# Hybrid attention block with gated linear attention and PEER expert lookup

A Trainium2 kernel in Tile, and a series of changes to it. Each change is traced through the code, then its result is given.

The kernel handles 1024 tokens in two groups of 512: `prelude` runs norm, projections, gated linear attention, sliding-window attention and the query top-16, `select` turns the scores into expert indices and gates, and `gather_block` fetches expert rows by indirect DMA and combines them. The projections of `proj_T` and `proj_tok` take each float32 operand as two float32r parts and add three matmuls in PSUM. Results cross from `prelude` to `gather_block` through the DRAM tiles `h2d`, `x1d` and `gate2d`, and from `select` through `sm` tiles with five slots. PSUM pool `ps` serves the short-lived matmul tiles, and pool `pg` holds the longer-lived tiles of `gather_block`. Semaphores are generated from the tracked reads and writes of each tile, and a tile waits for a free slot of its tag.

## The inputs

The reference program's inputs, by name, type and shape:

~~~text
x: float32 [1, 1024, 1024]
c: float32 [1, 1024]
w_ada: float32 [1, 1024, 6144]
b_ada: float32 [1, 6144]
norm1_g: float32 [1, 1024]
norm2_g: float32 [1, 1024]
w_in: float32 [1, 1024, 2320]
w_gla_alpha: float32 [1, 16, 256]
b_gla_alpha: float32 [1, 256]
gla_norm_g: float32 [1, 512]
swa_sinks: float32 [1, 8]
swa_norm_g: float32 [1, 512]
w_out: float32 [1, 1024, 1024]
w_peer_q: float32 [1, 1024, 2048]
peer_keys_1: float32 [1, 128, 128]
peer_keys_2: float32 [1, 128, 128]
peer_u: float32 [1, 16384, 1024]
peer_v: float32 [1, 16384, 1024]
final_g: float32 [1024]
~~~

## The kernel

This version passes the check below.

~~~python
from contextlib import ExitStack
import concourse.bass as bass
import concourse.tile as tile
from concourse import mybir
from concourse._compat import with_exitstack
from concourse.masks import make_identity
F = mybir.dt.float32
R = mybir.dt.float32r
U32 = mybir.dt.uint32
U8 = mybir.dt.uint8
BF = mybir.dt.bfloat16
AF = mybir.ActivationFunctionType
AL = mybir.AluOpType
PSUM = bass.MemoryType.PSUM
DRAM = bass.MemoryType.DRAM
X = mybir.AxisListType.X
S = 1024
D = 1024
NB = S // 128
GT = 512
GB = GT // 128
NG = S // GT
LEVELS = (64, 32, 16, 8, 4, 2, 1)
NL = len(LEVELS) + 1
PAIRS = (0, 4, 1, 5, 2, 6, 3, 7)
LOW = -3.0e38
def bc(ap, shape):
    return ap.to_broadcast(list(shape))
@with_exitstack
def hymba_peer_kernel(ctx, tc, x, c, w_adaT, b_adaT, g1T, g2T, w_in, w_alpha, b_alphaT,
                      gcatT, sinks, w_out, w_q, keysT, peer_u, peer_v, final_g, c_bias, c_lvl, c_iota, out):
    nc = tc.nc
    V, A, PE, SP, GP = nc.vector, nc.scalar, nc.tensor, nc.sync, nc.gpsimd
    cp = ctx.enter_context(tc.tile_pool(name="cp", bufs=1))
    dp = ctx.enter_context(tc.tile_pool(name="dp", bufs=1, space=DRAM))
    gp = ctx.enter_context(tc.tile_pool(name="gp", bufs=6))
    sm = ctx.enter_context(tc.tile_pool(name="sm", bufs=2))
    ps = ctx.enter_context(tc.tile_pool(name="ps", bufs=3, space=PSUM))
    pg = ctx.enter_context(tc.tile_pool(name="pg", bufs=1, space=PSUM))
    def cst(name, shape, dt=F):
        return cp.tile(shape, dt, name=name, tag=name)
    def pst(name):
        return ps.tile([128, 512], F, name=name, tag="ps")
    ident = cst("ident", [128, 128])
    make_identity(nc, ident)
    mhalf = cst("mhalf", [128, 4])
    V.memset(mhalf, -0.5)
    x1d = [dp.tile([128, D], F, name=f"x1d{b}", tag=f"x1d{b}") for b in range(NB)]
    h2d = [dp.tile([8, 128, GT], F, name=f"h2d{g}", tag=f"h2d{g}") for g in range(NG)]
    badaT = cst("badaT", [128, 48])
    SP.dma_start(badaT, b_adaT)
    g1c = cst("g1c", [128, 8])
    SP.dma_start(g1c, g1T)
    g2c = cst("g2c", [128, 8])
    SP.dma_start(g2c, g2T)
    baT = cst("baT", [128, 2])
    SP.dma_start(baT, b_alphaT)
    gcat = cst("gcat", [128, 8])
    SP.dma_start(gcat, gcatT)
    sink = cst("sink", [128, 8])
    SP.dma_start(sink, sinks[0:1, :].to_broadcast([128, 8]))
    walpha = cst("walpha", [16, 256])
    SP.dma_start(walpha, w_alpha)
    modT = cst("modT", [128, 48])
    A1 = cst("A1", [128, 8])
    A2 = cst("A2", [128, 8])
    gate1 = cst("gate1", [128, D])
    gate2d = dp.tile([128, D], F, name="gate2d", tag="gate2d")
    def mod_part(cact, part):
        for j in range(part * 8, part * 8 + 8):
            t = w4t("wada")
            SP.dma_start(t, w_adaT[j])
            V.tensor_tensor_reduce(out=t, in0=t, in1=cact, scale=1.0, scalar=badaT[:, j:j + 1], op0=AL.mult, op1=AL.add,
                                   accum_out=modT[:, j:j + 1])
    def row_of(dst, part):
        rep = w4t("rep", [128, 8, 128])
        V.tensor_copy(rep, bc(modT[:, part * 8:part * 8 + 8].unsqueeze(2), [128, 8, 128]))
        for half in range(2):
            p = pst("row")
            for j in range(4):
                PE.matmul(p[:, j * 128:(j + 1) * 128], lhsT=rep[:, half * 4 + j], rhs=ident, start=True, stop=True)
            A.activation(dst[:, half * 512:half * 512 + 512], p, AF.Copy)
    kk = cst("kk", [128, 2, 128])
    bias = cst("bias", [128, 8, 256], BF)
    lvl = cst("lvl", [128, NL, 128], U8)
    iota = cst("iota", [128, 16])
    reset = cst("reset", [128, GT])
    state = cst("state", [128, 2, 128])
    wz = [cst(f"wz{i}", [128, 32 * 32 + 32]) for i in range(2)]
    def late_consts():
        t = w4t("lvlf", [128, NL, 128])
        SP.dma_start(t, c_lvl)
        V.tensor_copy(lvl, t)
        GP.dma_start(bias, c_bias)
        SP.dma_start(kk, keysT)
        SP.dma_start(iota, c_iota[0:1, :].to_broadcast([128, 16]))
        V.memset(reset, 1.0)
        V.memset(reset.rearrange("p (b t) -> p b t", t=128)[:, :, 0:1], 0.0)
        V.memset(state, 0.0)
        for t in wz:
            V.memset(t, 0.0)
    def w4t(name, shape=(128, D), dt=F):
        return w4.tile(list(shape), dt, name=name, tag="w4")
    def rstd_of(src, n, name):
        junk = w4t("junk")
        ss = sm.tile([128, 1], F, name=name + "s", tag="ss", bufs=6)
        A.activation(junk[:, :n], src, AF.Square, accum_out=ss)
        v = sm.tile([128, 1], F, name=name + "v", tag="sv", bufs=6)
        V.tensor_scalar(out=v, in0=ss, scalar1=1.0 / n, scalar2=1e-6, op0=AL.mult, op1=AL.add)
        r = sm.tile([128, 1], F, name=name + "r", tag="sr", bufs=6)
        GP.tensor_tensor(r, v, mhalf[:, 0:1], AL.pow)
        return r
    def split_w(src, kn, width, tag="w"):
        hl = wp.tile([128, 2, kn, width], R, name="whl", tag="whl", bufs=3)
        A.activation(hl[:, 0], src, AF.Copy)
        V.tensor_tensor(hl[:, 1], src, hl[:, 0], AL.subtract)
        return hl
    def load_chunk(w, ci):
        res = []
        for hk in range(2):
            raw = wp.tile([128, 4, 256], F, name="wraw", tag="wraw", bufs=2)
            SP.dma_start(raw, w[ci, hk])
            res.append(split_w(raw, 4, 256))
        return res
    def mm3(p, lh, rh, first, last):
        PE.matmul(p, lhsT=lh[0], rhs=rh[0], start=first, stop=False)
        PE.matmul(p, lhsT=lh[0], rhs=rh[1], start=False, stop=False)
        PE.matmul(p, lhsT=lh[1], rhs=rh[0], start=False, stop=last)
    def proj_T(ch, hT, mt, evac):
        p = pst("pT")
        for k in range(8):
            w = ch[k // 4]
            cs = slice(mt * 128, mt * 128 + 128)
            mm3(p, (w[:, 0, k % 4, cs], w[:, 1, k % 4, cs]), (hT[:, 0, k], hT[:, 1, k]), k == 0, k == 7)
        evac(p)
    def proj_tok(ch, hT, b, evac):
        p = pst("pK")
        for k in range(8):
            w = ch[k // 4]
            ts = slice(b * 128, b * 128 + 128)
            mm3(p[:, :256], (hT[:, 0, k, ts], hT[:, 1, k, ts]), (w[:, 0, k % 4], w[:, 1, k % 4]), k == 0, k == 7)
        evac(p[:, :256])
    def transpose_split(blocks, hT, k, mul, add=None, spill=None):
        p = pst("tr")
        for i, a in enumerate(blocks):
            PE.transpose(p[:, i * 128:(i + 1) * 128], a, ident)
        t = w2.tile([128, GT], F, name="trt", tag="w2")
        if add is None:
            V.tensor_scalar(out=t, in0=p, scalar1=mul, scalar2=None, op0=AL.mult)
        else:
            V.tensor_scalar(out=t, in0=p, scalar1=mul, scalar2=add, op0=AL.mult, op1=AL.add)
        A.activation(hT[:, 0, k], t, AF.Copy)
        V.tensor_tensor(hT[:, 1, k], t, hT[:, 0, k], AL.subtract)
        if spill is not None:
            SP.dma_start(spill, t)
    def prelude(g):
        t0 = g * GT
        xn = []
        for b in range(GB):
            xt = w4t("xt")
            SP.dma_start(xt, x[t0 + b * 128:t0 + b * 128 + 128, :])
            r = rstd_of(xt, D, "n1")
            V.tensor_scalar(out=xt, in0=xt, scalar1=r, scalar2=None, op0=AL.mult)
            xn.append(xt)
        if g == 0:
            cact = w4t("cact")
            SP.dma_start(cact, c[0:1, :].to_broadcast([128, D]))
            A.activation(cact, cact, AF.Silu)
            mod_part(cact, 1)
            mod_part(cact, 0)
            V.scalar_tensor_tensor(out=A1, in0=modT[:, 8:16], scalar=1.0, in1=g1c, op0=AL.add, op1=AL.mult)
        hT = hp.tile([128, 2, 8, GT], R, name="hT", tag="hT")
        for k in range(8):
            transpose_split([xn[b][:, k * 128:(k + 1) * 128] for b in range(GB)], hT, k, A1[:, k:k + 1], modT[:, k:k + 1])
        qg = w4t("qg", [128, 2, GT])
        kg = w4t("kg", [128, 2, GT])
        ks2 = hp.tile([128, 128 + GT], F, name="ks2", tag="ks2", bufs=2)
        vs2 = hp.tile([128, 1 + GB, 128], F, name="vs2", tag="vs2", bufs=2)
        if g:
            V.tensor_copy(ks2[:, :128], prev[0][:, GT:])
            V.tensor_copy(vs2[:, 0], prev[1][:, GB])
        prev[:] = [ks2, vs2]
        alr = hp.tile([16, GT], F, name="alr", tag="alr")
        for ci in (0, 1, 4):
            ch = load_chunk(w_in, ci)
            for mt in range(2):
                if ci == 0:
                    proj_T(ch, hT, mt, lambda p, mt=mt: A.activation(qg[:, mt], p, AF.Copy, scale=0.125))
                elif ci == 1:
                    proj_T(ch, hT, mt, lambda p, mt=mt: A.activation(kg[:, mt], p, AF.Copy))
                elif mt == 0:
                    proj_T(ch, hT, mt, lambda p: A.activation(ks2[:, 128:], p, AF.Copy))
                else:
                    proj_T(ch, hT, mt, lambda p: V.tensor_copy(alr, p[0:16, :]))
        if g == 0:
            late_consts()
        bcum = w4t("bcum", [128, 2, GT])
        for i in range(2):
            p = pst("z")
            PE.matmul(p, lhsT=walpha[:, i * 128:(i + 1) * 128], rhs=alr, start=True, stop=True)
            zm = w2.tile([128, GT], F, name="zm", tag="w2")
            V.tensor_scalar(out=zm, in0=p, scalar1=baT[:, i:i + 1], scalar2=0.0, op0=AL.add, op1=AL.min)
            za = w2.tile([128, GT], F, name="za", tag="w2")
            A.activation(za, p, AF.Abs, bias=baT[:, i:i + 1])
            A.activation(za, za, AF.Exp, scale=-1.0)
            A.activation(za, za, AF.Ln, bias=1.0)
            V.tensor_tensor(zm, zm, za, AL.subtract)
            V.tensor_tensor_scan(bcum[:, i], reset, zm, 0.0, AL.mult, AL.add)
        qs = [w4t(f"qs{i}", [128, 2, GT]) for i in range(2)]
        for ci in (2, 3):
            ch = load_chunk(w_in, ci)
            for mt in range(2):
                proj_T(ch, hT, mt, lambda p, mt=mt: A.activation(qs[ci - 2][:, mt], p, AF.Copy, scale=0.125))
        vg = [w4t(f"vg{i}", [128, 2, 512]) for i in range(2)]
        rg = [w4t(f"rg{i}", [128, 2, 512]) for i in range(2)]
        for ci in (5, 6, 7, 8, 9):
            ch = load_chunk(w_in, ci)
            for b in range(GB):
                if ci == 5:
                    proj_tok(ch, hT, b, lambda p, b=b: A.activation(vs2[:, 1 + b], p[:, :128], AF.Copy))
                elif ci < 8:
                    proj_tok(ch, hT, b, lambda p, b=b: A.activation(vg[b // 2][:, b % 2, (ci - 6) * 256:(ci - 5) * 256], p, AF.Copy))
                else:
                    proj_tok(ch, hT, b, lambda p, b=b: A.activation(rg[b // 2][:, b % 2, (ci - 8) * 256:(ci - 7) * 256], p, AF.Silu))
        if g == 0:
            mod_part(cact, 2)
            mod_part(cact, 3)
            mod_part(cact, 4)
            mod_part(cact, 5)
            V.scalar_tensor_tensor(out=A2, in0=modT[:, 32:40], scalar=1.0, in1=g2c, op0=AL.add, op1=AL.mult)
            row_of(gate1, 2)
            t = w4t("g2row")
            row_of(t, 5)
            SP.dma_start(gate2d, t)
        ST = [w4t(f"ST{i}", [128, GB, 2, 128]) for i in range(2)]
        for i in range(2):
            V.memset(ST[i], 0.0)
        qf, kf, bf = (t.rearrange("p i t -> p (i t)") for t in (qg, kg, bcum))
        for li in range(NL):
            if li < len(LEVELS):
                m = LEVELS[li]
                e = w4t("e")
                ev, bv, qv, kv = (t.rearrange("p (s u) -> p s u", u=2 * m) for t in (e, bf, qf, kf))
                n = 2 * GT // (2 * m)
                ref = bc(bv[:, :, m - 1:m], [128, n, m])
                V.tensor_tensor(ev[:, :, m:], bv[:, :, m:], ref, AL.subtract)
                V.tensor_tensor(ev[:, :, :m], ref, bv[:, :, :m], AL.subtract)
                A.activation(e, e, AF.Exp, scale=1.0 / 16)
                V.tensor_tensor(ev[:, :, m:], ev[:, :, m:], qv[:, :, m:], AL.mult)
                V.tensor_tensor(ev[:, :, :m], ev[:, :, :m], kv[:, :, :m], AL.mult)
                ek = eq = e.rearrange("p (i t) -> p i t", i=2)
            else:
                ek, eq = kg, qg
            for bp in range(GB // 2):
                pp = [pst(f"lv{i}") for i in range(2)]
                for b in (2 * bp, 2 * bp + 1):
                    cols = slice(b * 128, b * 128 + 128)
                    for h in range(4):
                        rows = slice((h % 2) * 64, (h % 2) * 64 + 64)
                        o = (b % 2 * 2 + h // 2) * 128
                        PE.matmul(pp[h % 2][:, o:o + 128], lhsT=ek[rows, h // 2, cols], rhs=eq[rows, h // 2, cols], start=True, stop=True)
                for i in range(2):
                    V.copy_predicated(ST[i][:, 2 * bp:2 * bp + 2].rearrange("p b h t -> p (b h) t"), bc(lvl[:, li:li + 1, :], [128, 4, 128]),
                                      pp[i].rearrange("p (a t) -> p a t", t=128))
        eb = w4t("eb")
        A.activation(eb, bf, AF.Exp, scale=1.0 / 16)
        blast = bcum.rearrange("p i (b t) -> p (i b) t", t=128)[:, :, 127:128]
        dec = sm.tile([128, 2 * GB], F, name="dec", tag="dec")
        A.activation(dec.unsqueeze(2), blast, AF.Exp, scale=1.0 / 16)
        V.tensor_tensor(eb, eb, qf, AL.mult)
        kb = w4t("kb")
        V.tensor_tensor(kb.rearrange("p (b t) -> p b t", t=128), bc(blast, [128, 2 * GB, 128]),
                        bf.rearrange("p (b t) -> p b t", t=128), AL.subtract)
        A.activation(kb, kb, AF.Exp, scale=1.0 / 16)
        V.tensor_tensor(kb, kb, kf, AL.mult)
        eb = eb.rearrange("p (i t) -> p i t", i=2)
        kb = kb.rearrange("p (i t) -> p i t", i=2)
        for b in range(GB):
            cols = slice(b * 128, b * 128 + 128)
            po2 = [pst(f"po{i}") for i in range(2)]
            pos = [po2[h % 2][:, (h // 2) * 128:(h // 2) * 128 + 128] for h in range(4)]
            for h in range(4):
                rows = slice((h % 2) * 64, (h % 2) * 64 + 64)
                hc = slice(h * 128, h * 128 + 128)
                PE.matmul(pos[h], lhsT=ST[h % 2][:, b, h // 2], rhs=vg[b // 2][:, b % 2, hc], start=True, stop=False)
                PE.matmul(pos[h], lhsT=eb[rows, h // 2, cols], rhs=state[rows, h // 2], start=False, stop=True)
            pk = pst("pk")
            for i in range(2):
                PE.transpose(pk[:, i * 128:(i + 1) * 128], kb[:, i, cols], ident)
            kt = w2.tile([128, 256], F, name="kt", tag="w2")
            A.activation(kt, pk[:, :256], AF.Copy)
            pu = pst("pu")
            for h in range(4):
                PE.matmul(pu[(h % 2) * 64:(h % 2) * 64 + 64, (h // 2) * 128:(h // 2) * 128 + 128], lhsT=kt[:, h * 64:h * 64 + 64],
                          rhs=vg[b // 2][:, b % 2, h * 128:h * 128 + 128], start=True, stop=True)
            for i in range(2):
                V.scalar_tensor_tensor(out=state[:, i], in0=state[:, i], scalar=dec[:, i * GB + b:i * GB + b + 1],
                                       in1=pu[:, i * 128:(i + 1) * 128], op0=AL.mult, op1=AL.add)
            junk = w2.tile([128, 512], F, name="gj", tag="w2")
            ss = sm.tile([128, 4], F, name="gss", tag="gss")
            for h in range(4):
                A.activation(junk[:, h * 128:(h + 1) * 128], pos[h], AF.Square, accum_out=ss[:, h:h + 1])
            V.tensor_scalar(out=ss, in0=ss, scalar1=1.0 / 128, scalar2=1e-6, op0=AL.mult, op1=AL.add)
            rr = sm.tile([128, 4], F, name="grr", tag="grr")
            GP.tensor_tensor(rr, ss, mhalf, AL.pow)
            for h in range(4):
                hc = slice(h * 128, h * 128 + 128)
                gt = rg[b // 2][:, b % 2, hc]
                V.scalar_tensor_tensor(out=gt, in0=pos[h], scalar=rr[:, h:h + 1], in1=gt, op0=AL.mult, op1=AL.mult)
        cs_ = [w4t(f"cs{i}", [128, 2, 512]) for i in range(2)]
        for b in range(GB):
            blk = g * GB + b
            cols = slice(b * 128, b * 128 + 128)
            k0 = 128 if blk == 0 else 0
            W = 256 - k0
            po = pst("so")
            mx = sm.tile([128, 8], F, name="mx", tag="mx")
            sume = sm.tile([128, 8], F, name="sume", tag="sume")
            for hb in range(2):
                sc = w4t("sc", [128, 4, 256])
                pp = [pst(f"sp{v}") for v in range(2)]
                for u in range(2):
                    for v in range(2):
                        rows = slice(v * 64, v * 64 + 64)
                        PE.matmul(pp[v][:, u * 256:u * 256 + W], lhsT=qs[hb][rows, u, cols],
                                  rhs=ks2[rows, b * 128 + k0:b * 128 + 256], start=True, stop=True)
                for u in range(2):
                    for v in range(2):
                        h = hb * 4 + u * 2 + v
                        V.tensor_tensor_reduce(out=sc[:, u * 2 + v, :W], in0=pp[v][:, u * 256:u * 256 + W], in1=bias[:, h, k0:], scale=1.0,
                                               scalar=sink[:, h:h + 1], op0=AL.add, op1=AL.max, accum_out=mx[:, h:h + 1])
                hs = slice(hb * 4, hb * 4 + 4)
                nm = sm.tile([128, 4], F, name="nm", tag="nm")
                V.tensor_scalar(out=nm, in0=mx[:, hs], scalar1=-1.0, scalar2=None, op0=AL.mult)
                for u in range(4):
                    A.activation(sc[:, u, :W], sc[:, u, :W], AF.Exp, bias=nm[:, u:u + 1], accum_out=sume[:, hb * 4 + u:hb * 4 + u + 1])
                nk = W // 128
                pT = w4t("pT", [128, 8, 128])
                for u2 in range(2):
                    pp = pst("pp")
                    for u in range(2):
                        for kk_ in range(nk):
                            o = (u * nk + kk_) * 128
                            PE.transpose(pp[:, o:o + 128], sc[:, u2 * 2 + u, kk_ * 128:(kk_ + 1) * 128], ident)
                    A.activation(pT[:, u2 * 4:u2 * 4 + 2 * nk], pp[:, :256 * nk].rearrange("p (a t) -> p a t", t=128), AF.Copy)
                for u in range(4):
                    h = PAIRS[hb * 4 + u]
                    for kk_ in range(nk):
                        kvc = (h // 4) * 64
                        PE.matmul(po[:, h * 64:h * 64 + 64], lhsT=pT[:, (u // 2) * 4 + (u % 2) * nk + kk_],
                                  rhs=vs2[:, b + 2 - nk + kk_, kvc:kvc + 64], start=kk_ == 0, stop=kk_ == nk - 1)
            es = sm.tile([128, 8], F, name="es", tag="es")
            V.tensor_tensor(es, sink, mx, AL.subtract)
            A.activation(es, es, AF.Exp)
            V.tensor_tensor(es, es, sume, AL.add)
            V.reciprocal(es, es)
            ow = w2.tile([128, 512], F, name="ow", tag="w2")
            V.tensor_tensor(ow.rearrange("p (k j d) -> p j k d", k=2, j=4), po.rearrange("p (k j d) -> p j k d", k=2, j=4),
                            bc(es.rearrange("p (j k) -> p j k", k=2).unsqueeze(3), [128, 4, 2, 64]), AL.mult)
            r = rstd_of(ow, 512, "sw")
            V.tensor_scalar(out=cs_[b // 2][:, b % 2], in0=ow, scalar1=r, scalar2=None, op0=AL.mult)
        cT_ = hp.tile([128, 2, 8, GT], R, name="cT", tag="hT")
        for k in range(8):
            src = rg if k < 4 else cs_
            kc = slice(k % 4 * 128, k % 4 * 128 + 128)
            transpose_split([src[b // 2][:, b % 2, kc] for b in range(GB)], cT_, k, gcat[:, k:k + 1])
        ys = [w4t(f"y{b}") for b in range(GB)]
        for ci in range(4):
            ch = load_chunk(w_out, ci)
            cs = slice(ci * 256, ci * 256 + 256)
            for b in range(GB):
                proj_tok(ch, cT_, b, lambda p, b=b: V.tensor_tensor(ys[b][:, cs], p, gate1[:, cs], AL.mult))
        for b in range(GB):
            blk = g * GB + b
            xt = w4t("xr")
            SP.dma_start(xt, x[blk * 128:blk * 128 + 128, :])
            V.tensor_tensor(xt, xt, ys[b], AL.add)
            SP.dma_start(x1d[blk], xt)
            r = rstd_of(xt, D, "n2")
            V.tensor_scalar(out=ys[b], in0=xt, scalar1=r, scalar2=None, op0=AL.mult)
        h2T = hp.tile([128, 2, 8, GT], R, name="h2T", tag="hT")
        for k in range(8):
            transpose_split([ys[b][:, k * 128:(k + 1) * 128] for b in range(GB)], h2T, k, A2[:, k:k + 1], modT[:, 24 + k:25 + k], h2d[g][k])
        vt = w4t("vals", [128, GB, 8, 2, 16])
        it = w4t("idxs", [128, GB, 8, 2, 16], U32)
        vals = [vt[:, b] for b in range(GB)]
        idxs = [it[:, b] for b in range(GB)]
        for hd in range(8):
            ch = load_chunk(w_q, hd)
            qT = w4t("qT", [128, 2, GT])
            for mt in range(2):
                proj_T(ch, h2T, mt, lambda p, mt=mt: A.activation(qT[:, mt], p, AF.Copy))
            for b in range(GB):
                p = pst("sk")
                for a in range(2):
                    PE.matmul(p[:, a * 128:(a + 1) * 128], lhsT=qT[:, a, b * 128:(b + 1) * 128], rhs=kk[:, a], start=True, stop=True)
                s = w2.tile([128, 2, 128], F, name="s", tag="w2")
                A.activation(s, p[:, :256].rearrange("p (a n) -> p a n", a=2), AF.Copy)
                for a in range(2):
                    top16(s[:, a], vals[b][:, hd, a], idxs[b][:, hd, a], 128)
        return vals, idxs
    def top16(s, v, i, n):
        V.max(out=v[:, 0:8], in_=s)
        V.max_index(i[:, 0:8], v[:, 0:8], s)
        V.match_replace(out=s, in_to_replace=v[:, 0:8], in_values=s, imm_value=LOW)
        V.max(out=v[:, 8:16], in_=s)
        V.max_index(i[:, 8:16], v[:, 8:16], s)
    def select(vals, idxs):
        ci = sm.tile([128, 8, 16], U32, name="ci", tag="ci")
        sc = sm.tile([128, 8, 16], F, name="tsc", tag="tsc")
        for hb in range(2):
            cand = w4t("cand", [128, 4, 16, 16])
            hs = slice(hb * 4, hb * 4 + 4)
            V.tensor_tensor(cand, bc(vals[:, hs, 0].unsqueeze(3), [128, 4, 16, 16]), bc(vals[:, hs, 1].unsqueeze(2), [128, 4, 16, 16]), AL.add)
            for h in range(4):
                top16(cand[:, h].rearrange("p a b -> p (a b)"), sc[:, hb * 4 + h], ci[:, hb * 4 + h], 256)
        idf = sm.tile([128, 8, 2, 16], F, name="idf", tag="idf")
        V.tensor_copy(idf, idxs)
        half = sm.tile([128, 8, 16], U32, name="half", tag="half")
        halff = sm.tile([128, 8, 16], F, name="halff", tag="halff")
        ee = [sm.tile([128, 8, 16], F, name=f"e{a}", tag=f"e{a}") for a in range(2)]
        for a in range(2):
            if a == 0:
                V.tensor_scalar(out=half, in0=ci, scalar1=4, scalar2=None, op0=AL.logical_shift_right)
            else:
                V.tensor_scalar(out=half, in0=ci, scalar1=15, scalar2=None, op0=AL.bitwise_and)
            V.tensor_copy(halff, half)
            for hb in range(2):
                hs = slice(hb * 4, hb * 4 + 4)
                oh = w4t("oh", [128, 4, 16, 16])
                V.tensor_tensor(oh, bc(halff[:, hs].unsqueeze(3), [128, 4, 16, 16]),
                                bc(iota.unsqueeze(1).unsqueeze(1), [128, 4, 16, 16]), AL.is_equal)
                V.tensor_tensor(oh, oh, bc(idf[:, hs, a].unsqueeze(2), [128, 4, 16, 16]), AL.mult)
                V.tensor_reduce(out=ee[a][:, hs], in_=oh, axis=X, op=AL.add)
        ex = sm.tile([128, 128], F, name="ex", tag="ex")
        V.scalar_tensor_tensor(out=ex, in0=ee[0].rearrange("p h s -> p (h s)"), scalar=128.0, in1=ee[1].rearrange("p h s -> p (h s)"),
                               op0=AL.mult, op1=AL.add)
        exi = sm.tile([128, 128], U32, name="exi", tag="exi", bufs=GB + 1)
        V.tensor_copy(exi, ex)
        p = pst("ext")
        PE.transpose(p[:, :128], ex, ident)
        exT = sm.tile([128, 128], U32, name="exT", tag="exT", bufs=GB + 1)
        V.tensor_copy(exT, p[:, :128])
        gates = sm.tile([128, 8, 16], F, name="gates", tag="gates", bufs=GB + 1)
        V.tensor_tensor(gates, sc, bc(sc[:, :, 0:1], [128, 8, 16]), AL.subtract)
        A.activation(gates, gates, AF.Exp)
        gs = sm.tile([128, 8], F, name="gs", tag="gs")
        V.tensor_reduce(out=gs, in_=gates, axis=X, op=AL.add)
        V.reciprocal(gs, gs)
        V.tensor_tensor(gates, gates, bc(gs.unsqueeze(2), [128, 8, 16]), AL.mult)
        return exi, exT, gates.rearrange("p h s -> p (h s)")
    def gather_block(blk, sel):
        exi, exT, gates = sel
        g, b = divmod(blk, GB)
        h2 = gp.tile([128, 8, 128], F, name="h2l", tag="g")
        GP.dma_start(h2, h2d[g][:, :, b * 128:b * 128 + 128].rearrange("k p t -> p k t"))
        h2p = pg.tile([128, D], F, name="h2p", tag="h2p")
        for k in range(8):
            PE.transpose(h2p[:, k * 128:(k + 1) * 128], h2[:, k], ident)
        a = sm.tile([128, 128], F, name="acts", tag="acts")
        for j in range(128):
            u = gp.tile([128, D], F, name="u", tag="g")
            GP.indirect_dma_start(out=u, out_offset=None, in_=peer_u, in_offset=bass.IndirectOffsetOnAxis(ap=exi[:, j:j + 1], axis=0))
            V.tensor_tensor_reduce(out=u, in0=u, in1=h2p, scale=1.0, scalar=0.0, op0=AL.mult, op1=AL.add, accum_out=a[:, j:j + 1])
        w = sm.tile([128, 128], F, name="wts", tag="wts")
        A.activation(w, a, AF.Gelu)
        V.tensor_tensor(w, w, gates, AL.mult)
        p = pg.tile([128, 512], F, name="wT", tag="wT")
        PE.transpose(p[:, :128], w, ident)
        wT = sm.tile([128, 4, 4, 8], F, name="wTs", tag="wTs")
        A.activation(wT, p[:, :128].rearrange("p (q r t) -> p r q t", q=4, r=4), AF.Copy)
        po = pg.tile([128, D], F, name="peer", tag="peer")
        for r in range(4):
            w = wz[r % 2]
            V.tensor_copy(w[:, 31:31 + 1024].rearrange("p (q t z) -> p q t z", q=4, t=8)[:, :, :, 0], wT[:, r])
            for t in range(8):
                for q in range(4):
                    v = gp.tile([128, D], F, name="v", tag="g")
                    tok = q * 32 + r * 8 + t
                    lo = 31 + (q * 8 + t) * 32 - (r * 8 + t)
                    GP.indirect_dma_start(out=v, out_offset=None, in_=peer_v, in_offset=bass.IndirectOffsetOnAxis(ap=exT[:, tok:tok + 1], axis=0))
                    for hf in range(2):
                        PE.matmul(po[q * 32:q * 32 + 32, hf * 512:hf * 512 + 512], lhsT=w[:, lo:lo + 32], rhs=v[:, hf * 512:hf * 512 + 512],
                                  start=r + t == 0, stop=r == 3 and t == 7, skip_group_check=True)
        x1 = gp.tile([128, D], F, name="x1l", tag="g")
        GP.dma_start(x1, x1d[blk])
        y = gp.tile([128, D], F, name="yl", tag="g")
        GP.dma_start(y, gate2d)
        V.tensor_tensor(y, po, y, AL.mult)
        V.tensor_tensor(x1, x1, y, AL.add)
        ss = sm.tile([128, 1], F, name="fs", tag="fss")
        A.activation(y, x1, AF.Square, accum_out=ss)
        v_ = sm.tile([128, 1], F, name="fv", tag="fsv")
        V.tensor_scalar(out=v_, in0=ss, scalar1=1.0 / D, scalar2=1e-6, op0=AL.mult, op1=AL.add)
        r = sm.tile([128, 1], F, name="fr", tag="fsr")
        GP.tensor_tensor(r, v_, mhalf[:, 0:1], AL.pow)
        GP.dma_start(y, final_g[0:1, :].to_broadcast([128, D]))
        V.scalar_tensor_tensor(out=x1, in0=x1, scalar=r, in1=y, op0=AL.mult, op1=AL.mult)
        GP.dma_start(out[blk * 128:blk * 128 + 128, :], x1)
    with ExitStack() as pre:
        wp = pre.enter_context(tc.tile_pool(name="wp", bufs=2))
        hp = pre.enter_context(tc.tile_pool(name="hp", bufs=1))
        w4 = pre.enter_context(tc.tile_pool(name="w4", bufs=13))
        w2 = pre.enter_context(tc.tile_pool(name="w2", bufs=4))
        prev = []
        for g in range(NG):
            vals, idxs = prelude(g)
            sels = [select(vals[b], idxs[b]) for b in range(GB)]
            for b in range(GB):
                gather_block(g * GB + b, sels[b])
_INS = ['x', 'c', 'w_adaT', 'b_adaT', 'g1T', 'g2T', 'w_in', 'w_alpha', 'b_alphaT', 'gcatT', 'sinks',
        'w_out', 'w_q', 'keysT', 'peer_u', 'peer_v', 'final_g', 'c_bias', 'c_lvl', 'c_iota']
def layout(x, c, w_ada, b_ada, norm1_g, norm2_g, w_in, w_gla_alpha, b_gla_alpha, gla_norm_g, swa_sinks, swa_norm_g, w_out,
           w_peer_q, peer_keys_1, peer_keys_2, peer_u, peer_v, final_g):
    import numpy as np
    f32 = np.float32
    cols = lambda v: np.ascontiguousarray(v.reshape(-1, 128).T)
    wa = w_ada[0]
    w_adaT = np.ascontiguousarray(wa.T).reshape(48, 128, D)
    wi = w_in[0]
    o = np.cumsum([0, 256, 256, 512, 16, 512, 512, 128, 128])
    sec = [wi[:, o[i]:o[i + 1]] for i in range(8)]
    q_s = sec[5].reshape(D, 8, 64)[:, list(PAIRS)].reshape(D, 512)
    z = lambda n: np.zeros((D, n), f32)
    wcat = np.concatenate([sec[0], sec[1], q_s, sec[6], sec[3], z(112), sec[7], z(128), sec[2], sec[4]], axis=1)
    chunks = lambda w: np.ascontiguousarray(w.reshape(2, 4, 128, -1, 256).transpose(3, 0, 2, 1, 4))
    slopes = 2.0 ** -(np.arange(8) + 1.0)
    dist = np.arange(128)[:, None] + 128 - np.arange(256)[None]
    bias = np.where(((dist >= 0) & (dist < 128))[None], -slopes[:, None, None] * dist, -1e30)[list(PAIRS)]
    i = np.arange(128)
    lvl = np.zeros((128, NL, 128), f32)
    for n, m in enumerate(LEVELS):
        lvl[:, n] = (i[:, None] // (2 * m) == i[None] // (2 * m)) & (i[:, None] % (2 * m) < m) & (i[None] % (2 * m) >= m)
    lvl[:, NL - 1] = np.eye(128)
    return dict(
        x=x[0], c=c, w_adaT=w_adaT, b_adaT=cols(b_ada[0]), g1T=cols(norm1_g[0]), g2T=cols(norm2_g[0]),
        w_in=chunks(wcat), w_alpha=w_gla_alpha[0], b_alphaT=cols(b_gla_alpha[0]),
        gcatT=cols(np.concatenate([gla_norm_g[0], swa_norm_g[0]])), sinks=swa_sinks[:, list(PAIRS)], w_out=chunks(w_out[0]), w_q=chunks(w_peer_q[0]),
        keysT=np.stack([peer_keys_1[0].T, peer_keys_2[0].T], axis=1), peer_u=peer_u[0], peer_v=peer_v[0], final_g=final_g[None],
        c_bias=bias.transpose(1, 0, 2).astype(f32), c_lvl=lvl, c_iota=np.arange(16, dtype=f32)[None])
def kernel(**inputs):
    import numpy as np
    import concourse.bacc as bacc
    from concourse.bass_utils import run_bass_kernel_spmd
    ins = layout(**{k: np.asarray(v) for k, v in inputs.items()})
    nc = bacc.Bacc("TRN2", target_bir_lowering=False, num_devices=1)
    arrays, args = {}, []
    for name in _INS:
        a = np.ascontiguousarray(ins[name])
        arrays[f"in_{name}_dram"] = a
        args.append(nc.dram_tensor(f"in_{name}_dram", a.shape, mybir.dt.from_np(a.dtype), kind="ExternalInput").ap())
    args.append(nc.dram_tensor("out_dram", (S, D), F, kind="ExternalOutput").ap())
    with tile.TileContext(nc) as tc:
        hymba_peer_kernel(tc, *args)
    r = run_bass_kernel_spmd(nc, [arrays], core_ids=[0])
    return r.results[0]["out_dram"][None]
~~~

## The check

Each version is built for the chip and then run in the instruction-level simulator with its race detector on. The run must end, and the outputs must be finite and agree with the reference within bounds. A version can fail by a data race (a PSUM bank conflict among them), a semaphore race, a deadlock, NaN or inf, wrong values, a read of memory that it has not written, or a refusal by the build. The simulator fills memory that was never written with NaN and refuses most reads of bytes that still belong to an earlier tile. Tile gives a tile its slot at its first write; tiles of one tag take their slots in the order in which the code first writes them, while other ready work may be reordered; a deadlock over slots is found when the kernel is built.

## Change 1, to the kernel above

~~~diff
--- before.py
+++ after.py
@@ -35,7 +35,7 @@
     dp = ctx.enter_context(tc.tile_pool(name="dp", bufs=1, space=DRAM))
     gp = ctx.enter_context(tc.tile_pool(name="gp", bufs=6))
     sm = ctx.enter_context(tc.tile_pool(name="sm", bufs=2))
-    ps = ctx.enter_context(tc.tile_pool(name="ps", bufs=3, space=PSUM))
+    ps = ctx.enter_context(tc.tile_pool(name="ps", bufs=4, space=PSUM))
     pg = ctx.enter_context(tc.tile_pool(name="pg", bufs=1, space=PSUM))
     def cst(name, shape, dt=F):
         return cp.tile(shape, dt, name=name, tag=name)
~~~

The change raises `bufs` of the PSUM pool `ps` from 3 to 4 and leaves the pool `pg`, with its tags `h2p`, `wT` and `peer`, as it was. Two things are to be checked: whether the slots of `ps` and `pg` together fit in the eight PSUM banks of a partition, and whether each `pst` tile is read out before a later tile takes its slot.

`pst` makes every tile as `ps.tile([128, 512], F, ...)` under the one tag `"ps"`. 512 floats are 2048 bytes per partition, exactly one bank, so `bufs=4` reserves four banks. Pool `pg` has `bufs=1` and three tags. `h2p` and `peer` are `[128, D]` with `D = 1024`, 4096 bytes or two banks each, and `wT` is `[128, 512]`, one bank. That makes five banks for `pg` and nine for both pools. The Trainium skill's page "PSUM — Partial Sum Buffer" gives a partition eight banks. Both pools stay open for the whole kernel, so they cannot share.

The reading order of the `pst` tiles is sound. The most that are open at once is three: `po2[0]`, `po2[1]` and `pk`, where `pk` is copied to `kt` before `pu` is written. Four slots would serve this with one to spare.

The space decides. `ps` takes four banks, four are left, and `pg` asks for five, so the pool cannot be placed and the kernel is not built.

Verdict: the build refuses it.

Result: the version was refused by the build.

~~~text
ValueError: Not enough space for pool "pg" with 10 kb per partition, max_allocated=0 in MemoryType.PSUM. There was 4 banks left
  Pool allocated at kernel.py:39
  line 554, in kernel: hymba_peer_kernel(tc, *args)
~~~

## Change 2, to the kernel above

~~~diff
--- before.py
+++ after.py
@@ -35,7 +35,7 @@
     dp = ctx.enter_context(tc.tile_pool(name="dp", bufs=1, space=DRAM))
     gp = ctx.enter_context(tc.tile_pool(name="gp", bufs=6))
     sm = ctx.enter_context(tc.tile_pool(name="sm", bufs=2))
-    ps = ctx.enter_context(tc.tile_pool(name="ps", bufs=3, space=PSUM))
+    ps = ctx.enter_context(tc.tile_pool(name="ps", bufs=4, space=PSUM))
     pg = ctx.enter_context(tc.tile_pool(name="pg", bufs=1, space=PSUM))
     def cst(name, shape, dt=F):
         return cp.tile(shape, dt, name=name, tag=name)
@@ -453,7 +453,7 @@
         exi, exT, gates = sel
         g, b = divmod(blk, GB)
         h2 = gp.tile([128, 8, 128], F, name="h2l", tag="g")
-        GP.dma_start(h2, h2d[g][:, :, b * 128:b * 128 + 128].rearrange("k p t -> p k t"))
+        SP.dma_start(h2, h2d[g][:, :, b * 128:b * 128 + 128].rearrange("k p t -> p k t"))
         h2p = pg.tile([128, D], F, name="h2p", tag="h2p")
         for k in range(8):
             PE.transpose(h2p[:, k * 128:(k + 1) * 128], h2[:, k], ident)
@@ -465,7 +465,7 @@
         w = sm.tile([128, 128], F, name="wts", tag="wts")
         A.activation(w, a, AF.Gelu)
         V.tensor_tensor(w, w, gates, AL.mult)
-        p = pg.tile([128, 512], F, name="wT", tag="wT")
+        p = pst("wT")
         PE.transpose(p[:, :128], w, ident)
         wT = sm.tile([128, 4, 4, 8], F, name="wTs", tag="wTs")
         A.activation(wT, p[:, :128].rearrange("p (q r t) -> p r q t", q=4, r=4), AF.Copy)
~~~

The change gives `ps` four slots, takes the `wT` tile of `gather_block` from `pst` instead of `pg`, and issues the `h2` load from `SP`. Two things are to be checked: whether `ps` and the remaining tags of `pg` together fit in eight PSUM banks, and whether `wT` can take its turn in tag `ps` among the tiles of `select` and the next `prelude` without a circular wait.

A `pst` tile is 512 floats per partition, 2048 bytes, so four slots of tag `ps` take four banks. With `p = pst("wT")`, pool `pg` keeps only `h2p` and `peer`, each `[128, D]` of `F`: 4096 bytes, two banks, one slot. The sum is 4 + 2 + 2 = 8, and both pools fit.

In code order tag `ps` goes from the four `ext` tiles of `select` to four `wT` tiles, then to the `tr` tiles of `prelude(1)`. The four selections live together, because `exi`, `exT` and `gates` have `GB + 1`, five, slots. A `wT` tile waits for `w`, which needs `gates`, `h2p` and 128 gathers through the six slots of tag `g`. All of these precede it in code, and one activation into `wTs` releases it. It needs nothing from `prelude(1)`, so the wait runs one way.

The `h2` load on `SP` joins `F` to `F`. `h2d[g]` is a tracked tile, so the load waits for the spills to complete.

Verdict: it passes the check.

Result: the version passed the check.

## Change 3, on top of change 2

~~~diff
--- before.py
+++ after.py
@@ -483,20 +483,20 @@
                         PE.matmul(po[q * 32:q * 32 + 32, hf * 512:hf * 512 + 512], lhsT=w[:, lo:lo + 32], rhs=v[:, hf * 512:hf * 512 + 512],
                                   start=r + t == 0, stop=r == 3 and t == 7, skip_group_check=True)
         x1 = gp.tile([128, D], F, name="x1l", tag="g")
-        GP.dma_start(x1, x1d[blk])
+        SP.dma_start(x1, x1d[blk])
         y = gp.tile([128, D], F, name="yl", tag="g")
-        GP.dma_start(y, gate2d)
+        SP.dma_start(y, gate2d)
         V.tensor_tensor(y, po, y, AL.mult)
         V.tensor_tensor(x1, x1, y, AL.add)
-        ss = sm.tile([128, 1], F, name="fs", tag="fss")
+        ss = sm.tile([128, 1], F, name="fs", tag="ss", bufs=6)
         A.activation(y, x1, AF.Square, accum_out=ss)
-        v_ = sm.tile([128, 1], F, name="fv", tag="fsv")
+        v_ = sm.tile([128, 1], F, name="fv", tag="sv", bufs=6)
         V.tensor_scalar(out=v_, in0=ss, scalar1=1.0 / D, scalar2=1e-6, op0=AL.mult, op1=AL.add)
-        r = sm.tile([128, 1], F, name="fr", tag="fsr")
+        r = sm.tile([128, 1], F, name="fr", tag="sr", bufs=6)
         GP.tensor_tensor(r, v_, mhalf[:, 0:1], AL.pow)
-        GP.dma_start(y, final_g[0:1, :].to_broadcast([128, D]))
+        SP.dma_start(y, final_g[0:1, :].to_broadcast([128, D]))
         V.scalar_tensor_tensor(out=x1, in0=x1, scalar=r, in1=y, op0=AL.mult, op1=AL.mult)
-        GP.dma_start(out[blk * 128:blk * 128 + 128, :], x1)
+        SP.dma_start(out[blk * 128:blk * 128 + 128, :], x1)
     with ExitStack() as pre:
         wp = pre.enter_context(tc.tile_pool(name="wp", bufs=2))
         hp = pre.enter_context(tc.tile_pool(name="hp", bufs=1))
~~~

The change moves the last loads and the store of `gather_block` from `GP` to `SP` and puts `fs`, `fv` and `fr` under the tags of `rstd_of`. Two things are to be checked: whether tags `ss`, `sv` and `sr` can serve `gather_block` and the next `prelude` in code order without a circular wait, and whether the `final_g` load into `y` follows the `Square` activation's write of `y`.

`rstd_of` writes `ss` on `A`, reads it on `V` into `v`, and `GP` makes `r`; each caller reads `r` in its next instruction. `fs`, `fv` and `fr` form the same chain with the same shape, and `scalar_tensor_tensor` reads `fr` last. A group has 12 `rstd_of` chains and then four in `gather_block`, all on six slots. Every chain closes in code before the next one opens. The 17th tile, first in `prelude(1)`, follows `fs` of block 3, which needs `po`, `x1` and `y`. None of these comes from `prelude(1)`, and `gather_block` uses no `w4` slot that its `xt` tiles hold. The wait runs one way.

`A.activation(y, x1, AF.Square, accum_out=ss)` writes all of `y`, and the `final_g` load writes the same bytes. The tracked write-after-write makes `SP` wait for the activation. `scalar_tensor_tensor` then waits for the load's completion.

The loads from `x1d` and `gate2d` read tracked tiles, so they wait for the earlier stores to complete. All transfers are `F` to `F`.

Verdict: it passes the check.

Result: the version passed the check.

## Change 4, to the kernel above

~~~diff
--- before.py
+++ after.py
@@ -232,9 +232,10 @@
             t = w4t("g2row")
             row_of(t, 5)
             SP.dma_start(gate2d, t)
-        ST = [w4t(f"ST{i}", [128, GB, 2, 128]) for i in range(2)]
+        STt = [w4t(f"ST{i}", [128, 2, 4, 128]) for i in range(2)]
         for i in range(2):
-            V.memset(ST[i], 0.0)
+            V.memset(STt[i], 0.0)
+        ST = [STt[b // 2][:, b % 2] for b in range(GB)]
         qf, kf, bf = (t.rearrange("p i t -> p (i t)") for t in (qg, kg, bcum))
         for li in range(NL):
             if li < len(LEVELS):
@@ -251,17 +252,13 @@
                 ek = eq = e.rearrange("p (i t) -> p i t", i=2)
             else:
                 ek, eq = kg, qg
-            for bp in range(GB // 2):
-                pp = [pst(f"lv{i}") for i in range(2)]
-                for b in (2 * bp, 2 * bp + 1):
+            for b in range(GB):
+                p = pst("lv")
+                for h in range(4):
+                    rows = slice((h % 2) * 64, (h % 2) * 64 + 64)
                     cols = slice(b * 128, b * 128 + 128)
-                    for h in range(4):
-                        rows = slice((h % 2) * 64, (h % 2) * 64 + 64)
-                        o = (b % 2 * 2 + h // 2) * 128
-                        PE.matmul(pp[h % 2][:, o:o + 128], lhsT=ek[rows, h // 2, cols], rhs=eq[rows, h // 2, cols], start=True, stop=True)
-                for i in range(2):
-                    V.copy_predicated(ST[i][:, 2 * bp:2 * bp + 2].rearrange("p b h t -> p (b h) t"), bc(lvl[:, li:li + 1, :], [128, 4, 128]),
-                                      pp[i].rearrange("p (a t) -> p a t", t=128))
+                    PE.matmul(p[:, h * 128:(h + 1) * 128], lhsT=ek[rows, h // 2, cols], rhs=eq[rows, h // 2, cols], start=True, stop=True)
+                V.copy_predicated(ST[b], bc(lvl[:, li:li + 1, :], [128, 4, 128]), p.rearrange("p (h t) -> p h t", h=4))
         eb = w4t("eb")
         A.activation(eb, bf, AF.Exp, scale=1.0 / 16)
         blast = bcum.rearrange("p i (b t) -> p (i b) t", t=128)[:, :, 127:128]
~~~

The change regroups the level scores by block, with the four heads' matmuls in one `lv` tile and `ST` a list of per-block views of `STt`. Two things are to be checked: whether `ST[h % 2][:, b, h // 2]` in the `po` matmul still selects the scores of block `b` and head `h`, and whether matmuls from both 64-row halves may write one PSUM bank.

`ST = [STt[b // 2][:, b % 2] for b in range(GB)]` is a list of four views, one per block, each `[128, 4, 128]` as partition, head and column. The `po` matmul still says `lhsT=ST[h % 2][:, b, h // 2]`. There `h % 2` picks block 0 or 1, `b` picks a head, and `h // 2` picks a single column. At `b = 0`, `h = 0` the operand is `ST[0][:, 0, 0]`: 128 partitions with one element each. A matmul gives one output partition per stationary column, so this one yields 1 partition, while `pos[h]` has 128. The build refuses the call.

In the level loop `rows` is 0 to 63 for even heads and 64 to 127 for odd heads, and all four write 128-column pieces of one `lv` bank. The Trainium skill's page "PSUM — Partial Sum Buffer" states that different row tiles may not write one bank and quadrant at the same time. No line of the new loop keeps heads 0 and 1 apart, so this may be a second fault. It could show only in a run, and the shape is refused before anything runs.

Verdict: the build refuses it.

Result: the version was refused by the build.

~~~text
AssertionError: matmul output partition dimension mismatch: expected 1 (lhsT free dimension), but got 128
  line 551, in kernel: hymba_peer_kernel(tc, *args)
  line 504, in hymba_peer_kernel: vals, idxs = prelude(g)
  line 282, in prelude: PE.matmul(pos[h], lhsT=ST[h % 2][:, b, h // 2], rhs=vg[b // 2][:, b % 2, hc], start=True, stop=False)
~~~

## Change 5, on top of change 3

~~~diff
--- before.py
+++ after.py
@@ -35,7 +35,7 @@
     dp = ctx.enter_context(tc.tile_pool(name="dp", bufs=1, space=DRAM))
     gp = ctx.enter_context(tc.tile_pool(name="gp", bufs=6))
     sm = ctx.enter_context(tc.tile_pool(name="sm", bufs=2))
-    ps = ctx.enter_context(tc.tile_pool(name="ps", bufs=4, space=PSUM))
+    ps = ctx.enter_context(tc.tile_pool(name="ps", bufs=3, space=PSUM))
     pg = ctx.enter_context(tc.tile_pool(name="pg", bufs=1, space=PSUM))
     def cst(name, shape, dt=F):
         return cp.tile(shape, dt, name=name, tag=name)
@@ -453,7 +453,7 @@
         exi, exT, gates = sel
         g, b = divmod(blk, GB)
         h2 = gp.tile([128, 8, 128], F, name="h2l", tag="g")
-        SP.dma_start(h2, h2d[g][:, :, b * 128:b * 128 + 128].rearrange("k p t -> p k t"))
+        GP.dma_start(h2, h2d[g][:, :, b * 128:b * 128 + 128].rearrange("k p t -> p k t"))
         h2p = pg.tile([128, D], F, name="h2p", tag="h2p")
         for k in range(8):
             PE.transpose(h2p[:, k * 128:(k + 1) * 128], h2[:, k], ident)
@@ -465,7 +465,7 @@
         w = sm.tile([128, 128], F, name="wts", tag="wts")
         A.activation(w, a, AF.Gelu)
         V.tensor_tensor(w, w, gates, AL.mult)
-        p = pst("wT")
+        p = pg.tile([128, 512], F, name="wT", tag="wT")
         PE.transpose(p[:, :128], w, ident)
         wT = sm.tile([128, 4, 4, 8], F, name="wTs", tag="wTs")
         A.activation(wT, p[:, :128].rearrange("p (q r t) -> p r q t", q=4, r=4), AF.Copy)
~~~

The change returns `ps` to three slots, `wT` to `pg` and the `h2` load to `GP`, and keeps the `SP` transfers and shared statistics tags at the end of `gather_block`. Two things are to be checked: whether `ps` and `pg` together fit in eight PSUM banks, and whether tags `ss`, `sv` and `sr` can serve `gather_block` and the next `prelude` without a circular wait.

`ps` has three slots of `[128, 512]` floats, one bank each. `pg` holds `h2p` and `peer` at two banks each and `wT` at one, with one slot per tag. The sum is 3 + 2 + 1 + 2 = 8, which fits. Three `ps` slots suffice: the widest uses are `po2[0]`, `po2[1]` with `pk`, and `so` with the two `sp` tiles of the second half. `pk` is copied to `kt` before `pu` is written. Each `wT` is copied to `wTs` before the next block writes its own.

Tags `ss`, `sv` and `sr` have six slots and serve 12 `rstd_of` chains and four `gather_block` chains per group. Each chain runs from `A` to `V` to `GP`, and its `r` is read before the next chain opens in code. The first chain of `prelude(1)` stands behind `fs` of block 3, whose inputs `po`, `x1` and `y` come only from earlier code. No wait points back at `prelude(1)`, so no circle forms.

The `h2` load on `GP` reads tracked tile `h2d[g]`, so it waits for the spills.

Verdict: it passes the check.

Result: the version passed the check.

## Change 6, on top of change 3

~~~diff
--- before.py
+++ after.py
@@ -35,7 +35,7 @@
     dp = ctx.enter_context(tc.tile_pool(name="dp", bufs=1, space=DRAM))
     gp = ctx.enter_context(tc.tile_pool(name="gp", bufs=6))
     sm = ctx.enter_context(tc.tile_pool(name="sm", bufs=2))
-    ps = ctx.enter_context(tc.tile_pool(name="ps", bufs=4, space=PSUM))
+    ps = ctx.enter_context(tc.tile_pool(name="ps", bufs=3, space=PSUM))
     pg = ctx.enter_context(tc.tile_pool(name="pg", bufs=1, space=PSUM))
     def cst(name, shape, dt=F):
         return cp.tile(shape, dt, name=name, tag=name)
@@ -453,7 +453,7 @@
         exi, exT, gates = sel
         g, b = divmod(blk, GB)
         h2 = gp.tile([128, 8, 128], F, name="h2l", tag="g")
-        SP.dma_start(h2, h2d[g][:, :, b * 128:b * 128 + 128].rearrange("k p t -> p k t"))
+        GP.dma_start(h2, h2d[g][:, :, b * 128:b * 128 + 128].rearrange("k p t -> p k t"))
         h2p = pg.tile([128, D], F, name="h2p", tag="h2p")
         for k in range(8):
             PE.transpose(h2p[:, k * 128:(k + 1) * 128], h2[:, k], ident)
@@ -465,7 +465,7 @@
         w = sm.tile([128, 128], F, name="wts", tag="wts")
         A.activation(w, a, AF.Gelu)
         V.tensor_tensor(w, w, gates, AL.mult)
-        p = pst("wT")
+        p = pg.tile([128, 512], F, name="wT", tag="wT")
         PE.transpose(p[:, :128], w, ident)
         wT = sm.tile([128, 4, 4, 8], F, name="wTs", tag="wTs")
         A.activation(wT, p[:, :128].rearrange("p (q r t) -> p r q t", q=4, r=4), AF.Copy)
@@ -528,7 +528,7 @@
     dist = np.arange(128)[:, None] + 128 - np.arange(256)[None]
     bias = np.where(((dist >= 0) & (dist < 128))[None], -slopes[:, None, None] * dist, -1e30)[list(PAIRS)]
     i = np.arange(128)
-    lvl = np.zeros((128, NL, 128), f32)
+    lvl = np.zeros((128, NL, 128), np.uint8)
     for n, m in enumerate(LEVELS):
         lvl[:, n] = (i[:, None] // (2 * m) == i[None] // (2 * m)) & (i[:, None] % (2 * m) < m) & (i[None] % (2 * m) >= m)
     lvl[:, NL - 1] = np.eye(128)
~~~

The change returns `ps` to three slots, `wT` to `pg` and the `h2` load to `GP`, and makes the host array `lvl` in `layout` `np.uint8`. Two things are to be checked: whether `ps` and `pg` together fit in eight PSUM banks, and whether `SP.dma_start(t, c_lvl)` in `late_consts` joins a source and a destination whose dtypes that queue can transfer.

Pool `ps` reserves three banks, one for each `[128, 512]` slot of `F`. Pool `pg` reserves two banks for `h2p`, one for `wT` and two for `peer`, with `bufs=1`. That is 3 + 5 = 8 banks, so both pools are placed.

`layout` now builds `lvl` as `np.uint8` and hands it over as `c_lvl=lvl`. `kernel` declares each input with `mybir.dt.from_np(a.dtype)`, so `c_lvl` is a DRAM tensor of 1-byte integers. In `late_consts` the destination is `t = w4t("lvlf", [128, NL, 128])`, which takes the default `dt=F`, 4-byte floats. `SP.dma_start(t, c_lvl)` therefore has to convert each element.

The Trainium skill's page "DMA: Bandwidth & Descriptors" ties a cast during a DMA to transfers issued from GpSimd and says that this is enforced at build time. `GP.dma_start(bias, c_bias)` is such a transfer; this one is issued from `SP`. `V.tensor_copy(lvl, t)` converts only after the transfer. `prelude` calls `late_consts` when `g == 0`, so the build meets the line in the first group and stops.

Verdict: the build refuses it.

Result: the version was refused by the build.

~~~text
ValueError: only gpsimd can initiate dmas that cast (dtypes that differ, or float32r to float32r), but attempted to cast in_=AP(tensor=DRamTensorHandle(name='in_c_lvl_dram', shape=VecI64([128, 8, 128]), dtype=dt.uint8, base_partition=0, manual_sbuf_range=None, manual_base_name=None, donated_from=None), offset=0, ap=[[1024, 128], [128, 8], [1, 128]], const_val=None, runtime_checks=(), dep_tracking_offset=None) to out=AP(tensor=Tile(name='lvlf_484', shape=VecI64([128, 8, 128]), dtype=dt.float32, base_partition=0, manual_sbuf_range=None, manual_base_name=None, donated_from=None), offset=0, ap=[[1024, 128], [128, 8], [1, 128]], const_val=None, runtime_checks=(), dep_tracking_offset=None)
  line 554, in kernel: hymba_peer_kernel(tc, *args)
  line 507, in hymba_peer_kernel: vals, idxs = prelude(g)
  line 196, in prelude: late_consts()
[cut]
~~~
